# A change to a kernel

A Trainium2 kernel in raw Bass. Each change is traced through the code before it is run; then its result is given, and at the end why.

## The inputs

From the reference program:

~~~python
D_MODEL = 1024
BATCH = 1
SEQ = 256
DEPTH = 2
N_MIXERS = 4
D_FF = 2816
MEM_LEN = 256
X_HEADS = 4
X_HEAD_DIM = 128
X_WIDTH = X_HEADS * X_HEAD_DIM
POOL_WINDOWS = (2, 4, 8, 16)
POOL_GROUPS = len(POOL_WINDOWS)
POOL_GROUP_DIM = D_MODEL // POOL_GROUPS
DIFF_HEAD_DIM = 64
DIFF_HEADS = D_MODEL // (2 * DIFF_HEAD_DIM)
DIFF_QK = DIFF_HEADS * 2 * DIFF_HEAD_DIM
DIFF_V = DIFF_HEADS * 2 * DIFF_HEAD_DIM
Q_BLOCK = 128
MLSTM_HEADS = 4
MLSTM_HEAD_DIM = D_MODEL // MLSTM_HEADS
MLSTM_CONV = 4
MLSTM_CHUNK = 64
GLA_HEADS = 4
GLA_KEY_DIM = D_MODEL // 2 // GLA_HEADS
GLA_VALUE_DIM = D_MODEL // GLA_HEADS
GLA_GATE_RANK = 16
GLA_TAU = 16.0
GLA_CHUNK = 64
NORM_EPS = 1e-6
SUBLN_EPS = 1e-5
POOL_IN = D_MODEL + X_WIDTH
DIFF_IN = 2 * DIFF_QK + DIFF_V + X_WIDTH
MLSTM_IN = 4 * D_MODEL + 2 * MLSTM_HEADS + X_WIDTH
GLA_IN = 2 * GLA_HEADS * GLA_KEY_DIM + 2 * D_MODEL + GLA_GATE_RANK + X_WIDTH
MIX_OUT = D_MODEL + X_WIDTH
DEPTH_2 = 1
N_MEM = 256
NEG_INF = -1e30
def setup_inputs(seed=0):
    out = dict(first_inputs(seed))
    for name, value in second_inputs(seed + 1).items():
        if name != "x":
            out[name + "_2"] = value
    return out
def setup_inputs(seed=0):
    import zlib
    import numpy as np
    out = dict(_drawn_inputs(seed))
    spreads = {}
    factors = {'mem_norm_g': 5.274, 'diff_norm_g': 3.784}
    for name, (base, spread) in spreads.items():
        noise = np.random.default_rng([zlib.crc32(name.encode()), seed]).standard_normal(out[name].shape)
        drawn = base * np.exp(spread * noise) if base else spread * noise
        out[name] = __import__('jax').numpy.asarray(drawn.astype(out[name].dtype))
    for name, factor in factors.items():
        out[name] = (out[name] * factor).astype(out[name].dtype)
    return out
~~~

## The kernel

This version passes the check below. Parts that the changes do not touch are left out, as marked.

~~~python
import math
from contextlib import ExitStack
import numpy as np
import concourse.bass as bass
from concourse import mybir
F32 = mybir.dt.float32
F32R = mybir.dt.float32r
ALU = mybir.AluOpType
ACT = mybir.ActivationFunctionType
AX = mybir.AxisListType
P = 128
D = 1024
S = 256
KT = D // P
# ... lines 15 to 19 left out
RING = 3
# ... lines 21 to 31 left out
GAIN = {name: KT * n for n, name in enumerate(GAINS)}
DIFF_G = KT * len(GAINS)
N_VECS = DIFF_G + 1
TABLES = {}
# ... lines 36 to 42 left out
def tables():
    t = np.zeros((P, N_TABLES), np.float32)
    def put(name, a):
        at, width = TABLES[name]
# ... lines 47 to 83 left out
class Plan:
# ... lines 85 to 90 left out
        self.x_new = 0
# ... lines 92 to 94 left out
        self.stat = 0
# ... lines 96 to 99 left out
        self.y_copied = 0
# ... lines 101 to 106 left out
        self.mem = 0
        self.hn = 0
    def add(self, kind, **k):
        k["kind"] = kind
        self.items.append(k)
        return k
# ... lines 113 to 126 left out
    def statistic(self, of, slot):
        self.add("stat", n=self.stat, of=of, slot=slot)
        self.stat += 1
# ... lines 130 to 138 left out
        it = self.add("prep", gain=gain, resid=resid, first=self.acts, acts_free=self.acts_users,
                      x_new=self.x_new, y=self.y, y_chunk=self.y_chunk, x_turned=self.x_turned, n=self.stat,
                      double=double, wait=wait)
# ... lines 142 to 210 left out
    def project(self, source, col, dest, at, of="x"):
# ... lines 212 to 215 left out
    def project_tokens(self, source, col, dest, at, of="x"):
        for k_half in range(2):
            self.chunk("rows_half", (*source, "half", (k_half, col)), e=self.e, k_half=k_half, dest=dest, at=at,
                       of=of, acts=self.acts if of == "x" else self.mem, free=self.bank_free(2))
# ... lines 220 to 306 left out
        self.pl, self.units, self.which = pl, units, which
        self.squared = self.normed = self.split = 0
# ... lines 309 to 324 left out
def make_plan():
    pl = Plan()
# ... lines 327 to 331 left out
        pl.draining = True
        for step in steps:
            assert step() != "blocked"
        pl.draining = False
# ... lines 336 to 363 left out
    pl.draining = True
    while next(ticks, "end") != "end":
        pass
    pl.draining = False
# ... lines 368 to 376 left out
        pl.tile_at[t] = pl.mixed
# ... lines 378 to 396 left out
    for name, pair in (("q", 0), ("k", 0), ("q", 1), ("v", 0), ("k", 1), ("q", 2), ("k", 2), ("q", 3), ("k", 3),
                       ("v", 2)):
        mine = heads[2 * pair:2 * pair + 2]
        if name == "v":
            pl.project_tokens(w, 2 * D + pair * COLS, "v", pair * COLS)
            pl.ready_v(heads[2 * pair:2 * pair + 4])
        else:
            pl.project(w, {"q": 0, "k": D}[name] + pair * COLS, name, 2 * pair)
# ... lines 405 to 414 left out
    pl.ffn("ffn_w_up", "ffn_w_down", (1, 1), [
        lambda: pl.add("load_mem2_tok", c=pl.c),
        lambda: mem_stat(1),
        lambda: pl.spread("mem")])
    pl.prep("both", 0.5, pl.last_down, double=True)
    w = ("w_in_2", 0)
    moba = [unit_of(h, shape=CAUSAL, table="mask", scale=64 ** -0.5, q=("q", h // 2), k=("k", h // 2),
                    rows=(64 * (h % 2), 64 * (h % 2) + 64), v=("v", 64 * h), v_width=64, out="mix",
                    tile=h // 2, out_row=64 * (h % 2)) for h in range(8)]
    ret = [unit_of(h, shape=CAUSAL, table="decay", scale=1.0, q=("k", 4 + h // 2), k=("k", 6 + h // 2),
                   rows=(64 * (h % 2), 64 * (h % 2) + 64), v=("v", 512 + h * P), out="obuf") for h in range(4)]
    ticks = pl.ticks(moba[0:4] + ret + moba[4:8])
    norms = HeadNorms(pl, ret, "ret")
# ... lines 428 to 433 stand in the diff
    pl.ready(moba[0:4])
    pl.project(w, 1792, "k", 6)
    pl.rope("k", 4, "ret", pl.read - 1)
# ... lines 437 to 447 left out
    pl.add("gate_silu", read=pl.read - 1, at=0)
# ... lines 449 to 451 left out
    pl.add("gate_silu", read=pl.read - 1, at=2)
# ... lines 453 to 499 left out
def lay_out_chunk(inputs, source, out):
    name, idx, how, at = source
# ... lines 502 to 509 left out
        out.reshape(P, 4, 512)[...] = v.transpose(1, 0, 2)
    elif how == "cols":
        v = w.reshape(KT, P, -1)[:, :, at:at + COLS].transpose(1, 0, 2)
        out.reshape(P, KT, COLS)[...] = v
    elif how == "rows":
        v = w[2 * P * at:2 * P * (at + 1)].reshape(2, P, D).transpose(1, 0, 2)
        out.reshape(P, 2, D)[...] = v
    else:
        out.reshape(P, 8, COLS)[...] = w.reshape(8, P, COLS).transpose(1, 0, 2)
def build(nc, A, plan):
    items = plan.items
    N = plan.c
    assert len(plan.chunks) == N
    with ExitStack() as ctx:
        def sb(name, shape, dt=F32):
            return ctx.enter_context(nc.sbuf_tensor(name, shape, dt))
        def sem(name):
            return ctx.enter_context(nc.semaphore(name))
        raw = sb("raw", [P, RAW, CHUNK])
        w_hi = sb("w_hi", [P, RING, CHUNK], F32R)
        w_lo = sb("w_lo", [P, RING, CHUNK], F32R)
        x = sb("x_res", [P, 2, D])
        acts_h = sb("acts_h", [P, KT, S], F32R)
        acts_l = sb("acts_l", [P, KT, S], F32R)
        mix_h = sb("mix_h", [P, 12, S], F32R)
        mix_l = sb("mix_l", [P, 12, S], F32R)
        mem_k = sb("mem_k", [P, KT, S])
        mem_v = sb("mem_v", [P, 2, D])
        work = sb("work", [P, 3 * KT * S])
        obuf = sb("obuf", [P, KT, S])
        sq = sb("sq", [P, KT, S])
        four = sb("four", [P, 4, 512])
# ... lines 542 to 548 stand in the diff
        both_g = sb("both_g", [P, KT])
        tabs = sb("tabs", [P, N_TABLES])
        q_t = work[:, 0:KT * S].rearrange("p (k t) -> p k t", t=S)
        k_t = work[:, KT * S:2 * KT * S].rearrange("p (k t) -> p k t", t=S)
# ... lines 553 to 556 left out
        mem_tok = v_t
# ... lines 558 to 562 left out
        dests = {"q": q_t, "k": k_t, "xq": xq, "rg": xq, "mem_k": mem_k[:]}
        tok_dests = {"v": v_t, "mem_v": mem_v[:]}
        mem_sources = {"mem": k_t, "mem2": obuf[:]}
        mem_base = {"mem": MEM_TILE, "mem2": 4}
# ... lines 567 to 569 left out
        rotated = sq[:, 4:6, :]
        unread = [sq[:, 2 * b:2 * b + 2, :].rearrange("p a b -> p (a b)") for b in range(4)]
        p_slots = [four[:, 0, :], four[:, 1, :], sq[:, 6:8, :].rearrange("p a b -> p (a b)")]
# ... lines 573 to 581 stand in the diff
        lam_prod = masked[:, 1, 0:128].rearrange("p (a b) -> p a b", a=2)
        def table(name):
            at, width = TABLES[name]
            return tabs[:, at:at + width]
        def gain_col(name, kt):
            if name == "both":
                return both_g[:, kt:kt + 1]
            at = GAIN[name] + kt
            return vecs[:, at:at + 1]
        eps_col = {0: table("eps")[:, 0:1], 1: table("eps")[:, 1:2]}
        ident, ones = table("ident"), table("ones")
        acc_bank = [ctx.enter_context(nc.psum_tensor(f"acc{b}", [P, 512], F32)) for b in range(4)]
        prod_bank = [ctx.enter_context(nc.psum_tensor(f"prod{b}", [P, 512], F32)) for b in range(2)]
        aux = ctx.enter_context(nc.psum_tensor("aux", [P, 512], F32))
        o_bank = ctx.enter_context(nc.psum_tensor("o_bank", [P, 2, S], F32))
        acc = [b[:] for b in acc_bank]
        prod_flat = [b[:] for b in prod_bank]
        prod = [b[:].rearrange("p (a b) -> p a b", a=2) for b in prod_bank]
        score = acc[0:2]
        p_turned = acc[2:4]
# ... lines 602 to 606 left out
        lam_loaded = sem("lam_loaded")
        mem_loaded = sem("mem_loaded")
        mem_tok_loaded = sem("mem_tok_loaded")
        gain_row_loaded = sem("gain_row_loaded")
        hi_done = sem("hi_done")
        lo_done = sem("lo_done")
        chunk_used = sem("chunk_used")
# ... lines 614 to 621 left out
        x_new = sem("x_new")
# ... lines 623 to 625 left out
        mem_hi = sem("mem_hi")
        mem_lo = sem("mem_lo")
        y_squared = sem("y_squared")
# ... lines 629 to 636 stand in the diff
        score_done = sem("score_done")
        decayed = sem("decayed")
        max_done = sem("max_done")
# ... lines 640 to 657 left out
        by_name = {"acts_lo": acts_lo, "y_copied": y_copied, "exp_done": exp_done, "decayed": decayed,
# ... lines 659 to 678 left out
        def _(sp):
            weights = A["weights"]
            sp.dma_start(vecs[:], A["vecs"]).then_inc(vecs_loaded, 16)
            sp.dma_start(q_t[:, 0:4], A["x_t"][:, 0:4]).then_inc(xt_loaded[0], 16)
            sp.dma_start(raw[:, 0], weights[0]).then_inc(raw_loaded[0], 16)
            sp.dma_start(q_t[:, 4:8], A["x_t"][:, 4:8]).then_inc(xt_loaded[1], 16)
            sp.dma_start(raw[:, 1], weights[1]).then_inc(raw_loaded[1], 16)
            sp.dma_start(x[:], A["x"]).then_inc(x_loaded, 16)
            sp.dma_start(tabs[:], A["tabs"]).then_inc(tabs_loaded, 16)
# ... lines 688 to 698 left out
            for b in range(4):
                t, cols = piece(b)
                sp.wait_ge(x_new, first + b + 1)
                sp.dma_start(A["out"][:, t, cols], x[:, t, cols]).then_inc(stored, 16)
# ... lines 703 to 716 stand in the diff
                    pool.wait_ge(mixed, it["mixed"])
                    pool.dma_start(obuf[:], A["mem2_t"]).then_inc(mem_loaded, 16)
                elif kind == "second_squares":
                    pool.wait_ge(xf_done, 4)
                    pool.dma_start(grow[:], A["gain_rows"][1]).then_inc(gain_row_loaded, 16)
                elif kind == "post_sums" and it["row"] < 3:
                    pool.wait_ge(y_copied, it["y_copied"] + 4)
                    pool.dma_start(grow[:], A["gain_rows"][it["row"] + 1]).then_inc(gain_row_loaded, 16)
        @block.tensor
        def _(pe):
            seen = {"x": 0, "mem": 0, "mem2": 0}
            pending = []
            def column_passes(out, slot, a, moving_hi, moving_lo, first, last):
                wh, wl = w_hi[:, slot, a:a + P], w_lo[:, slot, a:a + P]
# ... lines 731 to 733 left out
            def token_passes(out, slot, a, still_hi, still_lo, first, last):
                wh, wl = w_hi[:, slot, a:a + 512], w_lo[:, slot, a:a + 512]
# ... lines 736 to 738 left out
            def operand(of):
                if of == "x":
                    return acts_lo, acts_h, acts_l, 0
                return mem_lo, mix_h, mix_l, mem_base[of]
# ... lines 743 to 763 left out
            def columns_chunk(it):
                ready, hi, lo, base = operand(it["of"])
                slot, bank = it["c"] % RING, prod[it["e"] % 2]
# ... lines 767 to 776 left out
                mm.then_inc(chunk_used, 1)
            def tokens_chunk(it):
                of = it["of"]
                ready, hi, lo, base = operand(of)
                slot, k_half = it["c"] % RING, it["k_half"]
# ... lines 782 to 797 left out
                mm.then_inc(chunk_used, 1)
            def down_chunk(it):
                slot = it["c"] % RING
                for b in range(4):
# ... lines 802 to 807 left out
                    if b == 3:
                        mm.then_inc(chunk_used, 1)
# ... lines 810 to 819 left out
            def group_chunk(it):
                pe.wait_ge(acts_lo, it["acts"])
                for g in range(4):
# ... lines 823 to 831 left out
                    mm.then_inc(group_done if g < 3 else chunk_used, 1)
# ... lines 833 to 901 left out
            for it in items:
# ... lines 903 to 936 left out
                elif kind == "spread":
                    pe.wait_ge(rstd_done, it["stat"])
                    reader(pe, it["aux_reader"])
                    for t in range(2):
                        mm = pe.matmul(aux[:, t * P:(t + 1) * P], rstd[it["slot"]][:, t:t + 1].broadcast_to([P, P]),
# ... lines 942 to 945 left out
                elif kind == "rope":
                    pe.wait_ge(prod_read, it["read"])
                    reader(pe, it["aux_reader"])
                    pe.matmul(aux[:], table("perm_" + it["which"]),
                              dests[it["dest"]][:, it["at"]:it["at"] + 2, :].rearrange("p a b -> p (a b)"),
# ... lines 951 to 957 left out
        def _(act):
            state = {"split": 0, "target": RING}
            def split(c):
                act.wait_ge(raw_loaded[c % RAW], 16 * (c // RAW + 1))
                if c >= RING:
                    act.wait_ge(chunk_used, c - RING + 1)
                act.copy(w_hi[:, c % RING], raw[:, c % RAW]).then_inc(hi_done, 1)
            def flush(upto=None):
                upto = state["target"] if upto is None else upto
# ... lines 967 to 975 stand in the diff
                    kt = 2 * bank + i
                    act.activation(acts_h[:, kt], acc[bank][:, i * S:(i + 1) * S], ACT.Copy,
                                   scale=gain_col(it["gain"], kt)).then_inc(acts_hi, 1)
            act.wait_ge(vecs_loaded, 16)
            for it in items:
                kind = it["kind"]
                if kind in ("up", "cols", "rows_half", "down", "group"):
                    flush()
                    if kind == "up" and it["k_half"]:
                        act.wait_ge(rstd_done, it["stat"])
                        for t in range(2):
                            if t:
                                act.wait_ge(chunk_used, it["c"] + 1)
# ... lines 989 to 993 left out
                            act.activation(gate_s[:, t], prod_flat[(it["e"] + t) % 2][:, 0:S], ACT.Silu,
                                           scale=rstd["x"][:, t:t + 1]).then_inc(silu_done, 1)
                    elif kind == "group":
                        for g in range(4):
                            if g < 3:
                                act.wait_ge(group_done, g + 1)
                            else:
                                act.wait_ge(chunk_used, it["c"] + 1)
                            for half in range(2):
                                act.activation(mix_h[:, 2 * g + half], prod[(it["e"] + g) % 2][:, half], ACT.Copy,
                                               scale=gain_col("pool_scale", 2 * g + half)).then_inc(mix_hi, 1)
                    state["target"] = it["c"] + 1 + RING
# ... lines 1006 to 1010 left out
                elif kind == "first_prep":
                    for kt in range(KT):
                        act.wait_ge(xt_loaded[kt // 4], 16)
                        act.activation(acts_h[:, kt], q_t[:, kt], ACT.Copy, scale=gain_col(it["gain"], kt)
                                       ).then_inc(acts_hi, 1)
                        if kt == 3:
                            flush(1)
                    flush(2)
# ... lines 1019 to 1025 stand in the diff
                    flush(state["target"] - 1)
                    act.wait_ge(chunk_used, it["acts_free"])
                    act.wait_ge(acts_lo, it["first"])
# ... lines 1029 to 1041 stand in the diff
                elif kind == "second_squares":
# ... lines 1043 to 1049 stand in the diff
                    for b in range(4):
                        if b < 3:
# ... lines 1052 to 1063 stand in the diff
                    if it["users"]:
                        act.wait_ge(chunk_used, it["users"])
# ... lines 1066 to 1074 stand in the diff
                elif kind == "tick":
                    if it["T"] and it["T"][0]["table"] != "decay":
                        unit, j = it["T"]
                        act.wait_ge(turned, unit["t"])
# ... lines 1079 to 1084 left out
                    if it["S"] and it["S"][0]["table"] != "decay":
# ... lines 1086 to 1089 left out
                        for t, (at, width) in enumerate(unit["shape"]):
                            ins = act.activation(p_slots[j % 3][:, at:at + width], src[:, at:at + width], ACT.Exp,
                                                 bias=small[:, j % 3, 2 + t:3 + t], scale=unit["scale"],
                                                 accum_out=small[:, j % 3, 4 + t:5 + t])
                        ins.then_inc(exp_done, 1)
# ... lines 1095 to 1104 left out
                elif kind == "pool_split":
                    act.wait_ge(chunk_used, it["acts_free"])
# ... lines 1107 to 1110 left out
                elif kind == "head_squares":
# ... lines 1112 to 1114 left out
                    act.activation(hn_sq, obuf[:, 2 * pair:2 * pair + 2], ACT.Square).then_inc(hn_squared, 1)
                elif kind == "head_norm":
                    act.wait_ge(aux_done, it["aux"] + 1)
                    act.activation(hn_root.rearrange("p a b -> p (a b)"), aux[:], ACT.Sqrt,
                                   bias=eps_col[1 if it["which"] == "diff" else 0],
                                   scale=1.0 / P).then_inc(hn_rooted, 1)
# ... lines 1121 to 1125 left out
                elif kind == "gate_silu":
                    act.wait_ge(prod_read, it["read"])
                    act.activation(xq[:, it["at"]:it["at"] + 2], xq[:, it["at"]:it["at"] + 2],
                                   ACT.Silu).then_inc(gated, 1)
                elif kind == "lambda":
                    act.wait_ge(lam_part, 1)
# ... lines 1132 to 1138 stand in the diff
                                  ALU.subtract).then_inc(lo_done, 1)
            def flush(upto=None):
                upto = state["target"] if upto is None else upto
                while state["split"] < min(upto, N):
                    split(state["split"])
                    state["split"] += 1
            def own(ins):
# ... lines 1146 to 1156 stand in the diff
                    kt = 2 * bank + i
                    dve.scalar_tensor_tensor(out=acts_l[:, kt], in0=acc[bank][:, i * S:(i + 1) * S],
                                             scalar=gain_col(it["gain"], kt), in1=acts_h[:, kt].bitcast(F32),
                                             op0=ALU.mult, op1=ALU.subtract).then_inc(acts_lo, 1)
            def add_piece(it, b):
                t, cols = piece(b)
                if it["resid"] == "post":
                    dve.scalar_tensor_tensor(out=x[:, t, cols], in0=ybuf[:, t, cols], scalar=rstd["y"][:, t:t + 1],
                                             in1=x[:, t, cols], op0=ALU.mult, op1=ALU.add).then_inc(x_new, 1)
# ... lines 1166 to 1168 left out
                else:
                    dve.wait_ge(chunk_used, it["y_chunk"])
                dve.scalar_tensor_tensor(out=x[:, t, cols], in0=acc[b], scalar=it["resid"], in1=x[:, t, cols],
                                         op0=ALU.mult, op1=ALU.add).then_inc(x_new, 1)
            def weights(it):
# ... lines 1174 to 1176 left out
                if unit["table"] == "decay":
# ... lines 1178 to 1180 left out
                    dve.tensor_tensor(p[:, 0:S], score[j % 2][:, 0:S], d, ALU.mult)
                    dve.tensor_tensor(p[:, S:S + P], score[j % 2][:, S:S + P], d[:, 0:P],
                                      ALU.mult).then_inc(decayed, 1)
                else:
                    dve.wait_ge(exp_done, unit["max_n"][comp])
                    own(dve.reciprocal(small[:, j % 3, 6:8], small[:, j % 3, 4:6]))
                    if comp == 0:
                        for t, (at, width) in enumerate(unit["shape"]):
                            ins = dve.tensor_scalar(p[:, at:at + width], p[:, at:at + width],
                                                    small[:, j % 3, 6 + t:7 + t], None, ALU.mult)
                        if last:
                            ins.then_inc(weights_done, 1)
                        else:
                            own(ins)
                    else:
                        own(dve.tensor_scalar(small[:, j % 3, 6:8], small[:, j % 3, 6:8], lam[:, 8:9], None,
                                              ALU.mult))
                        for t, (at, width) in enumerate(unit["shape"]):
                            ins = dve.scalar_tensor_tensor(
# ... lines 1200 to 1202 left out
                        ins.then_inc(weights_done, 1)
            def tick(it):
                if it["S"] and it["S"][0]["table"] != "decay":
# ... lines 1206 to 1208 left out
                    if unit["shape"] is not FULL:
                        slope = 1.0 if unit["slope"] is None else unit["slope"] / unit["scale"]
                        own(dve.scalar_tensor_tensor(out=masked[:, j % 2, :], in0=table(unit["table"]), scalar=slope,
                                                     in1=src[:, 0:384], op0=ALU.mult, op1=ALU.add))
                        src = masked[:, j % 2, :]
                    for t, (at, width) in enumerate(unit["shape"]):
                        ins = dve.tensor_reduce(small[:, j % 3, t:t + 1], src[:, at:at + width], AX.X, ALU.max,
                                                negate=True)
                    own(ins)
                    dve.tensor_scalar(small[:, j % 3, 2:4], small[:, j % 3, 0:2], unit["scale"], None,
                                      ALU.mult).then_inc(max_done, 1)
                if it["V"] and it["V"][0]["out"] == "mix":
# ... lines 1221 to 1223 left out
                    for n in range(unit["out_tiles"]):
                        ins = dve.tensor_tensor(mix_l[r0:r1, unit["tile"] + n], o_bank[r0:r1, n],
                                                mix_h[r0:r1, unit["tile"] + n].bitcast(F32), ALU.subtract)
                        ins.then_inc(mixed, 1)
            dve.wait_ge(vecs_loaded, 16)
            own(dve.tensor_tensor(both_g[:], vecs[:, GAIN["final_norm_g"]:GAIN["final_norm_g"] + KT],
                                  vecs[:, GAIN["g_pre_mix"]:GAIN["g_pre_mix"] + KT], ALU.mult))
            for it in items:
                kind = it["kind"]
                if kind in ("up", "cols", "rows_half", "down", "group"):
                    flush()
# ... lines 1235 to 1240 stand in the diff
                                dve.wait_ge(aux_done, it["turned"])
                            dve.scalar_tensor_tensor(
                                out=mid_tok[m % 2][:, t], in0=prod_flat[(it["e"] + t) % 2][:, S:2 * S],
# ... lines 1244 to 1249 stand in the diff
                            else:
                                dve.wait_ge(half_done, it["half"])
                            dve.tensor_scalar(tok_dests[it["dest"]][:, t, it["at"]:it["at"] + 512],
                                              prod_flat[(it["e"] + t) % 2],
                                              rstd["x" if it["of"] == "x" else "mem"][:, t:t + 1], None,
                                              ALU.mult).then_inc(prod_read, 1)
                    elif kind == "cols":
                        dve.wait_ge(rb_done, it["rb"])
                        dve.wait_ge(chunk_used, c + 1)
                        if it["dest"] == "u":
                            out = padded[:, it["at"]:it["at"] + 2, PAD:PAD + S]
                        else:
                            out = dests[it["dest"]][:, it["at"]:it["at"] + 2]
                        dve.tensor_tensor(out, prod[it["e"] % 2],
                                          bcast(rb_of["x" if it["of"] == "x" else "mem"], 2),
                                          ALU.mult).then_inc(prod_read, 1)
                    elif kind == "group":
                        for g in range(4):
                            for half in range(2):
                                tile = 2 * g + half
                                dve.wait_ge(mix_hi, it["mix_hi"] + 2 * g + 2)
                                dve.scalar_tensor_tensor(
                                    out=mix_l[:, tile], in0=prod[(it["e"] + g) % 2][:, half],
                                    scalar=gain_col("pool_scale", tile), in1=mix_h[:, tile].bitcast(F32),
                                    op0=ALU.mult, op1=ALU.subtract).then_inc(mixed, 1)
                    state["target"] = c + 1 + RING
# ... lines 1276 to 1282 left out
                elif kind == "first_prep":
                    for kt in range(KT):
                        dve.wait_ge(acts_hi, kt + 1)
                        dve.scalar_tensor_tensor(out=acts_l[:, kt], in0=q_t[:, kt], scalar=gain_col(it["gain"], kt),
                                                 in1=acts_h[:, kt].bitcast(F32), op0=ALU.mult, op1=ALU.subtract
                                                 ).then_inc(acts_lo, 1)
                        if kt == 3:
                            flush(1)
# ... lines 1291 to 1296 stand in the diff
                        lo_pair(it, 1)
                    else:
                        for b in range(3):
                            add_piece(it, b)
                        lo_pair(it, 0)
# ... lines 1302 to 1308 stand in the diff
                    dve.wait_ge(gain_row_loaded, 16)
                    dve.wait_ge(x_turned, it["x_turned"])
                    for b in range(4):
                        t, cols = piece(b)
                        dve.tensor_tensor(x[:, t, cols], x[:, t, cols], grow[:, cols], ALU.mult).then_inc(xf_done, 1)
                elif kind == "post_sums":
                    dve.wait_ge(gain_row_loaded, 16 * (it["row"] + 1))
                    for b in range(4):
                        t, cols = piece(b)
                        dve.wait_ge(y_squared, it["y_copied"] + b + 1)
                        dve.tensor_tensor(ybuf[:, t, cols], acc[b], grow[:, cols], ALU.mult).then_inc(y_copied, 1)
                elif kind == "mem_prep":
                    for n, (kt, tile) in enumerate(zip(it["kts"], it["tiles"])):
                        dve.wait_ge(mem_hi, it["first"] + n + 1)
# ... lines 1323 to 1349 stand in the diff
                                                 scalar=rstd["y"][:, t:t + 1], in1=x[:, t, cols], op0=ALU.mult,
                                                 op1=ALU.add).then_inc(x_new, 1)
                elif kind == "lambda":
                    dve.wait_ge(lam_loaded, 16)
                    own(dve.tensor_tensor(lam_prod, lamb[:, :, 0], lamb[:, :, 1], ALU.mult))
                    dve.tensor_reduce(lam[:, 0:2], lam_prod, AX.X, ALU.add).then_inc(lam_part, 1)
                    dve.wait_ge(lam_part, 2)
                    own(dve.tensor_tensor(lam[:, 4:5], lam[:, 3:4], lam[:, 2:3], ALU.subtract))
                    own(dve.tensor_scalar(lam[:, 8:9], lam[:, 4:5], -LAM_INIT, None, ALU.add))
                    own(dve.tensor_scalar(lam[:, 9:10], vecs[:, DIFF_G:DIFF_G + 1], 1.0 - LAM_INIT, None,
                                          ALU.mult))
# ... lines 1361 to 1364 left out
                elif kind == "rope":
                    dve.wait_ge(aux_done, it["aux"] + 1)
                    t = dests[it["dest"]][:, it["at"]:it["at"] + 2]
                    rot = rotated
                    own(dve.tensor_tensor(rot, aux[:].rearrange("p (a b) -> p a b", a=2),
                                          bcast(table("sin_" + it["which"]), 2), ALU.mult))
                    own(dve.tensor_tensor(t, t, bcast(table("cos_" + it["which"]), 2), ALU.mult))
                    dve.tensor_tensor(t, t, rot, ALU.add).then_inc(roped, 1)
# ... lines 1373 to 1403 left out
                elif kind == "head_norm":
# ... lines 1405 to 1409 left out
                    if it["which"] == "diff":
                        dve.scalar_tensor_tensor(out=hn_on, in0=src, scalar=lam[:, 9:10], in1=r, op0=ALU.mult,
                                                 op1=ALU.mult).then_inc(hn_scaled, 1)
# ... lines 1413 to 1420 left out
                        tile = HN_TILE[it["which"]] + 2 * pair + n
# ... lines 1422 to 1424 left out
def number(plan):
    plan.score_reader, plan.o_reader, plan.squares = {}, {}, {}
    aux_reader = None
    late_readers = []
    n = dict(acc_turned=0, decay=0, o_copied=0, rope=0, max=0, turned=0, o_hi=0, mix_hi=0, mixed=0, hn=0, half=0,
             row=0, squared=0)
    last_stat = {}
    mid_aux = {}
    spreads = [it for it in plan.items if it["kind"] == "spread"]
    for it in plan.items:
        kind = it["kind"]
        if kind == "tick":
            if it["S"]:
                unit, comp, j = it["S"]
                if unit["table"] != "decay":
                    n["max"] += 1
                    unit.setdefault("max_n", {})[comp] = n["max"]
                    plan.score_reader[j] = ("exp_done", n["max"])
                else:
                    n["decay"] += 1
                    unit["d"] = n["decay"]
                    plan.score_reader[j] = ("decayed", n["decay"])
                if j in plan.late_steps:
                    late_readers = late_readers[-1:] + [plan.score_reader[j]]
# ... lines 1449 to 1455 left out
            if it["V"]:
                unit = it["V"][0]
                if unit["out"] == "mix":
# ... lines 1459 to 1461 left out
                    plan.o_reader[unit["u"]] = ("mixed", n["mixed"])
                else:
                    n["o_copied"] += 1
                    plan.o_reader[unit["u"]] = ("o_copied", n["o_copied"])
        elif kind == "stat":
# ... lines 1467 to 1472 stand in the diff
        elif kind == "turn_mid":
            mid_aux[it["m"]] = it["aux"] + 1
            it["aux_reader"], aux_reader = aux_reader, ("mid_lo", it["m"] + 1)
# ... lines 1476 to 1482 left out
        elif kind == "post_sums":
            n["row"] += 1
            it["row"] = n["row"]
# ... lines 1486 to 1500 left out
        elif kind == "cols":
            slot = "x" if it["of"] == "x" else "mem"
            it["rb"] = next(s["n"] + 1 for s in spreads if s["slot"] == slot and s["stat"] >= last_stat[slot])
        elif kind == "down":
            it["t"] = n["acc_turned"]
        if kind in ("up", "rows_half"):
# ... lines 1507 to 1514 stand in the diff
        if kind in ("cols", "rows_half", "group", "up"):
            it["late_readers"], late_readers = late_readers, []
    assert n["mixed"] == plan.mixed
def kernel(**inputs):
# ... lines 1519 to 1521 left out
    plan = make_plan()
    number(plan)
    weights = np.empty((plan.c, P, CHUNK), np.float32)
    for n, source in enumerate(plan.chunks):
        lay_out_chunk(inputs, source, weights[n])
    g = inputs["norm_g"]
    gains = {f"norm_g{i}{j}": g[i, j] for i in range(2) for j in range(3)}
    gains.update(mem_norm_g=inputs["mem_norm_g"], pool_scale=inputs["pool_scale"][0],
                 final_norm_g=inputs["final_norm_g"])
# ... lines 1531 to 1535 left out
    rows = np.ascontiguousarray(np.broadcast_to(rows[:, None, :], (4, P, D)))
    arrays = {"x_t": features_first(inputs["x"]), "x": tokens_first(inputs["x"]),
              "mem_t": features_first(inputs["mem"]), "mem": tokens_first(inputs["mem"]),
# ... lines 1539 to 1542 left out
    A = {k: nc.dram_tensor(f"in_{k}_dram", a.shape, F32, kind="ExternalInput").ap() for k, a in arrays.items()}
    A["out"] = nc.dram_tensor("out_dram", (P, 2, D), F32, kind="ExternalOutput").ap()
# ... lines 1545 to 1548 left out
~~~

## The check

Each version is built for the chip and then run in the instruction-level simulator with its race detector on. The run must end, and the outputs must be finite and agree with the reference within bounds. A version can fail by a data race, a semaphore race, a deadlock, NaN or inf, wrong values, a read of memory that it has not written, or a refusal by the build. The simulator fills memory that was never written with NaN and refuses most reads of bytes that still belong to an earlier tile.

## Change 1, to the kernel above

~~~diff
--- before.py
+++ after.py
@@ -428,6 +428,7 @@
     pl.project(w, 0, "q", 0)
     pl.spread("x")
     pl.project(w, 512, "k", 0)
+    pl.add("scale_x", stat=pl.stat)
     pl.rope("q", 0, "moba", pl.read - 1)
     pl.project(w, 1536, "k", 4)
     pl.rope("k", 0, "moba", pl.read - 1)
@@ -542,7 +543,7 @@
         masked = sb("masked", [P, 2, 384])
         grow = sb("grow", [P, D])
         rb = sb("rb", [P, 2, S])
-        stats = sb("stats", [P, 16])
+        stats = sb("stats", [P, 22])
         small = sb("small", [P, 3, 8])
         lam = sb("lam", [P, 12])
         vecs = sb("vecs", [P, N_VECS])
@@ -573,9 +574,10 @@
         pt_slots = [four[:, 2, :], four[:, 3, :]]
         gate_s = four[:, 0, :].rearrange("p (t f) -> p t f", t=2)
         mid_tok = [four[:, 1 + n, :].rearrange("p (t f) -> p t f", t=2) for n in range(2)]
-        ss = stats[:, 0:4].rearrange("p (t h) -> p t h", t=2)
+        ss = [stats[:, at:at + 4].rearrange("p (t h) -> p t h", t=2) for at in (0, 18)]
         ms = stats[:, 4:6]
         root = stats[:, 6:8]
+        minus_half = stats[:, 16:18]
         rstd = {"x": stats[:, 8:10], "mem": stats[:, 10:12], "one": stats[:, 12:14], "y": stats[:, 14:16]}
         rb_of = {"x": rb[:, 0], "mem": rb[:, 1]}
         lamb = masked[:, 0, 0:256].rearrange("p (a b c) -> p a b c", a=2, b=2)
@@ -629,8 +631,7 @@
         y_copied = sem("y_copied")
         xf_done = sem("xf_done")
         squared = sem("squared")
-        ms_done = sem("ms_done")
-        rooted = sem("rooted")
+        pool_step = sem("pool_step")
         rstd_done = sem("rstd_done")
         rb_done = sem("rb_done")
         aux_done = sem("aux_done")
@@ -703,14 +704,39 @@
             sp.wait_ge(stored, 64)
         @block.gpsimd
         def _(pool):
-            pool.wait_ge(chunk_used, 1)
-            pool.dma_start(lamb, A["lambda"]).then_inc(lam_loaded, 16)
-            pool.dma_start(k_t, A["mem_t"]).then_inc(mem_loaded, 16)
-            pool.dma_start(mem_tok, A["mem"]).then_inc(mem_tok_loaded, 16)
-            pool.dma_start(grow[:], A["gain_rows"][0]).then_inc(gain_row_loaded, 16)
+            state = {"own": 0}
+            def own(ins):
+                ins.then_inc(pool_step, 1)
+                state["own"] += 1
+                pool.wait_ge(pool_step, state["own"])
+            def statistic(it):
+                n, r = it["n"], rstd[it["slot"]]
+                if it["of"] == "y":
+                    pool.wait_ge(y_squared, it["y_squared"])
+                else:
+                    pool.wait_ge(squared, plan.squares[n])
+                own(pool.tensor_tensor(ms, ss[n % 2][:, :, 0], ss[n % 2][:, :, 1], ALU.add))
+                if it["of"] == "xf":
+                    own(pool.tensor_tensor(ms, ms, rstd["one"], ALU.mult))
+                    own(pool.tensor_tensor(ms, ms, rstd["one"], ALU.mult))
+                own(pool.tensor_scalar(root, ms, 1.0 / D, 1e-6, ALU.mult, ALU.add))
+                if it["of"] == "xf":
+                    own(pool.tensor_tensor(root, root, minus_half, ALU.pow))
+                    pool.tensor_tensor(r, root, rstd["one"], ALU.mult).then_inc(rstd_done, 1)
+                else:
+                    pool.tensor_tensor(r, root, minus_half, ALU.pow).then_inc(rstd_done, 1)
+            own(pool.memset(minus_half, -0.5))
             for it in items:
                 kind = it["kind"]
-                if kind == "load_mem2_tok":
+                if kind == "stat":
+                    statistic(it)
+                    if it["n"] == 0:
+                        pool.wait_ge(chunk_used, 1)
+                        pool.dma_start(lamb, A["lambda"]).then_inc(lam_loaded, 16)
+                        pool.dma_start(k_t, A["mem_t"]).then_inc(mem_loaded, 16)
+                        pool.dma_start(mem_tok, A["mem"]).then_inc(mem_tok_loaded, 16)
+                        pool.dma_start(grow[:], A["gain_rows"][0]).then_inc(gain_row_loaded, 16)
+                elif kind == "load_mem2_tok":
                     pool.wait_ge(chunk_used, it["c"])
                     pool.dma_start(mem_tok, A["mem2"]).then_inc(mem_tok_loaded, 16)
                 elif kind == "load_mem2":
@@ -967,9 +993,11 @@
                 while state["split"] < min(upto, N):
                     split(state["split"])
                     state["split"] += 1
-            def square(source, b):
+            def square(source, b, n):
                 t, cols = piece(b)
-                return act.activation(unread[b], source, ACT.Square, accum_out=ss[:, t, b // 2:b // 2 + 1])
+                if b == 0 and n >= 2:
+                    act.wait_ge(rstd_done, n - 1)
+                return act.activation(unread[b], source, ACT.Square, accum_out=ss[n % 2][:, t, b // 2:b // 2 + 1])
             def acts_pair(it, bank):
                 act.wait_ge(x_turned, it["x_turned"] + bank + 1)
                 for i in range(2):
@@ -1019,7 +1047,7 @@
                     act.wait_ge(x_loaded, 16)
                     for b in range(4):
                         t, cols = piece(b)
-                        ins = square(x[:, t, cols], b)
+                        ins = square(x[:, t, cols], b, 0)
                     ins.then_inc(squared, 1)
                     act.wait_ge(tabs_loaded, 16)
                 elif kind == "prep":
@@ -1029,13 +1057,13 @@
                     for b in (0, 1):
                         act.wait_ge(x_new, it["x_new"] + b + 1)
                         t, cols = piece(b)
-                        square(x[:, t, cols], b)
+                        square(x[:, t, cols], b, it["n"])
                     acts_pair(it, 0)
                     acts_pair(it, 1)
                     for b in (2, 3):
                         act.wait_ge(x_new, it["x_new"] + b + 1)
                         t, cols = piece(b)
-                        ins = square(x[:, t, cols], b)
+                        ins = square(x[:, t, cols], b, it["n"])
                     ins.then_inc(squared, 1)
                     acts_pair(it, 2)
                     acts_pair(it, 3)
@@ -1043,7 +1071,7 @@
                     for b in range(4):
                         act.wait_ge(xf_done, b + 1)
                         t, cols = piece(b)
-                        ins = square(x[:, t, cols], b)
+                        ins = square(x[:, t, cols], b, it["n"])
                     ins.then_inc(squared, 1)
                 elif kind == "post_sums":
                     flush(state["target"] - 1)
@@ -1052,12 +1080,12 @@
                             act.wait_ge(acc_done, it["y"] + b - 2)
                         else:
                             act.wait_ge(chunk_used, it["y_chunk"])
-                        square(acc[b], b).then_inc(y_squared, 1)
+                        square(acc[b], b, it["n"]).then_inc(y_squared, 1)
                 elif kind == "mem_squares":
                     act.wait_ge(mem_tok_loaded, 16 * (it["which"] + 1))
                     for b in range(4):
                         t, cols = piece(b)
-                        ins = square(mem_tok[:, t, cols], b)
+                        ins = square(mem_tok[:, t, cols], b, it["n"])
                     ins.then_inc(squared, 1)
                 elif kind == "mem_prep":
                     act.wait_ge(mem_loaded, 16 if it["source"] == "mem" else 32)
@@ -1066,9 +1094,6 @@
                     for kt, tile in zip(it["kts"], it["tiles"]):
                         act.activation(mix_h[:, tile], mem_sources[it["source"]][:, kt], ACT.Copy,
                                        scale=gain_col(it["gain"], kt)).then_inc(mem_hi, 1)
-                elif kind == "stat":
-                    act.wait_ge(ms_done, it["n"] + 1)
-                    act.activation(root, ms, ACT.Sqrt, bias=eps_col[0], scale=1.0 / D).then_inc(rooted, 1)
                 elif kind == "spread":
                     act.wait_ge(aux_done, it["aux"] + 1)
                     act.copy(rb_of[it["slot"]], aux[:, 0:S]).then_inc(rb_done, 1)
@@ -1132,7 +1157,7 @@
                     act.activation(lam[:, 2:4], lam[:, 0:2], ACT.Exp).then_inc(lam_part, 1)
         @block.vector
         def _(dve):
-            state = {"split": 0, "target": RING, "own": 0, "ms": 0}
+            state = {"split": 0, "target": RING, "own": 0}
             def split(c):
                 dve.wait_ge(hi_done, c + 1)
                 dve.tensor_tensor(w_lo[:, c % RING], raw[:, c % RAW], w_hi[:, c % RING].bitcast(F32),
@@ -1146,11 +1171,6 @@
                 ins.then_inc(dve_step, 1)
                 state["own"] += 1
                 dve.wait_ge(dve_step, state["own"])
-            def mean_square(n):
-                if plan.squares[n]:
-                    dve.wait_ge(squared, plan.squares[n])
-                dve.tensor_tensor(ms, ss[:, :, 0], ss[:, :, 1], ALU.add).then_inc(ms_done, 1)
-                state["ms"] = n + 1
             def lo_pair(it, bank):
                 dve.wait_ge(acts_hi, it["first"] + 2 * bank + 2)
                 for i in range(2):
@@ -1235,6 +1255,7 @@
                     c = it["c"]
                     if kind == "up" and it["k_half"]:
                         m = it["m"]
+                        dve.wait_ge(rstd_done, it["stat"])
                         for t in range(2):
                             dve.wait_ge(silu_done, 2 * m + t + 1)
                             if m >= 2 and t == 0:
@@ -1244,6 +1265,7 @@
                                 scalar=rstd["x"][:, t:t + 1], in1=gate_s[:, t], op0=ALU.mult, op1=ALU.mult
                             ).then_inc(mid_done, 1)
                     elif kind == "rows_half" and it["k_half"]:
+                        dve.wait_ge(rstd_done, it["stat"])
                         for t in range(2):
                             if t:
                                 dve.wait_ge(chunk_used, c + 1)
@@ -1291,6 +1313,7 @@
                     flush(2)
                 elif kind == "prep":
                     if it["resid"] == "post":
+                        dve.wait_ge(rstd_done, it["n"])
                         for b in range(4):
                             add_piece(it, b)
                         lo_pair(it, 0)
@@ -1302,7 +1325,6 @@
                         lo_pair(it, 1)
                         add_piece(it, 3)
                     flush(state["target"] - 1)
-                    mean_square(it["n"])
                     lo_pair(it, 2)
                     lo_pair(it, 3)
                 elif kind == "second_squares":
@@ -1323,27 +1345,14 @@
                         dve.scalar_tensor_tensor(out=mix_l[:, tile], in0=mem_sources[it["source"]][:, kt],
                                                  scalar=gain_col(it["gain"], kt), in1=mix_h[:, tile].bitcast(F32),
                                                  op0=ALU.mult, op1=ALU.subtract).then_inc(mem_lo, 1)
-                elif kind == "stat":
-                    r = rstd[it["slot"]]
-                    if it["of"] == "xf":
-                        dve.wait_ge(squared, plan.squares[it["n"]])
-                        own(dve.tensor_tensor(ms, ss[:, :, 0], ss[:, :, 1], ALU.add))
-                        own(dve.tensor_tensor(ms, ms, rstd["one"], ALU.mult))
-                        dve.tensor_tensor(ms, ms, rstd["one"], ALU.mult).then_inc(ms_done, 1)
-                        dve.wait_ge(rooted, it["n"] + 1)
-                        own(dve.reciprocal(r, root))
-                        dve.tensor_tensor(r, r, rstd["one"], ALU.mult).then_inc(rstd_done, 1)
-                        dve.wait_ge(rstd_done, it["n"] + 1)
-                        for t in range(2):
-                            ins = dve.tensor_scalar(x[:, t], x[:, t], rstd["one"][:, t:t + 1], None, ALU.mult)
-                        own(ins)
-                    else:
-                        if state["ms"] <= it["n"]:
-                            mean_square(it["n"])
-                        dve.wait_ge(rooted, it["n"] + 1)
-                        dve.reciprocal(r, root).then_inc(rstd_done, 1)
-                        dve.wait_ge(rstd_done, it["n"] + 1)
+                elif kind == "scale_x":
+                    dve.wait_ge(xf_done, 4)
+                    dve.wait_ge(rstd_done, it["stat"])
+                    for t in range(2):
+                        ins = dve.tensor_scalar(x[:, t], x[:, t], rstd["one"][:, t:t + 1], None, ALU.mult)
+                    own(ins)
                 elif kind == "store":
+                    dve.wait_ge(rstd_done, plan.stat)
                     for b in range(4):
                         t, cols = piece(b)
                         dve.scalar_tensor_tensor(out=x[:, t, cols], in0=ybuf[:, t, cols],
@@ -1467,6 +1476,8 @@
             last_stat[it["slot"]] = it["n"] + 1
             if it["of"] != "y":
                 n["squared"] += 1
+            else:
+                it["y_squared"] = 4 * n["row"]
             plan.squares[it["n"]] = n["squared"] if it["of"] != "y" else None
         elif kind == "spread":
             it["aux_reader"], aux_reader = aux_reader, ("rb_done", it["n"] + 1)
@@ -1507,8 +1518,8 @@
             if it["k_half"]:
                 n["half"] += 1
                 it["half"] = n["half"]
+            it["stat"] = last_stat["x" if it["of"] == "x" else "mem"]
             if kind == "up":
-                it["stat"] = last_stat["x"]
                 if it["k_half"] and it["m"] >= 2:
                     it["turned"] = mid_aux[it["m"] - 2]
         it["late_readers"] = []
~~~

### Trace

1. Inventory, in diff order.
- The plan gains an item `scale_x` with `stat=pl.stat`, after the chunk for `k` 0.
- `stats` grows from 16 to 22 columns. `ss` becomes two views, 0:4 and 18:22, and `minus_half` takes 16:18.
- `ms_done` and `rooted` go, and `pool_step` comes.
- GpSimd gets `own`, `statistic` and a memset. Its first four DMAs move behind statistic 0.
- ACT `square` takes `n`, picks `ss[n % 2]` and waits `rstd_done` at b 0. The ACT square root goes.
- DVE loses `mean_square` and the `stat` branch. It gains `rstd_done` waits in `up`, `rows_half`, post `prep` and `store`, plus the `scale_x` branch.
- `number` sets `y_squared` and gives `rows_half` a `stat`.

2. Are the new columns disjoint and written before they are read? The ranges are ss0 0-3, ms 4-5, root 6-7, the rstd slots 8-15, minus_half 16-17 and ss1 18-21, which makes 22. The growth is 24 bytes per partition. Four pieces fill all four cells of an `ss` view. `own(pool.memset(minus_half, -0.5))` completes before any pow. No cell is read unwritten.

3. Are the GpSimd operands legal? Every one is SBUF, F32 and [P, 2], and none is in PSUM. The PSUM squares of `post_sums` are still done by ACT with `accum_out` into SBUF. The Trainium skill does not say whether GpSimd offers `pow` as a tensor-tensor operation, so some build risk stays. The base is mean plus 1e-6, hence positive, so an accepted pow gives a finite value.

4. Arithmetic. Ordinary case: ms = ss0+ss1, root = ms/D + 1e-6, r = root^-0.5. The old path was Sqrt(ms/D + eps) followed by a reciprocal, with the same value. Case `xf`: ms is multiplied twice by `rstd["one"]`, then pow, then times `rstd["one"]`. That repeats the removed DVE formula.

5. Same-engine hazards on GpSimd. Each intermediate is closed by `own`. The last write of r is not. Suppose statistic k writes "one" and k+1 is `xf`. Statistic k+1 first runs `own(... ms ...)`, then reads "one". The wait covers a later instruction than the write of "one". The skill's GPSIMD page has each core start instruction N+1 only after finishing its share of N, and completion needs all eight cores. So when `pool_step` arrives, "one" has landed on every core. The same wait protects `root` from being rewritten under the unclosed pow.

6. Is `ss` reused safely? n=0 and n=1 use different views and need no wait. At n=2, b=0, ACT waits `rstd_done` >= 1, so statistic 0 has read view 0. At n=5 it waits 4, so statistics 0 to 3 are done, and 3 is the last user of view 1. At the last n it waits n-1, which covers n-2. Later pieces follow on ACT's FIFO queue. The view matches provided each squares item carries the number of its own statistic. `prep` shows `n=self.stat`; the lines adding `post_sums`, `second_squares` and `mem_squares` are left out.

7. Does GpSimd read finished squares? For x, mem and xf it waits `squared` >= `plan.squares[n]`, and only the fourth square increments. ACT is FIFO, so the earlier three are covered. For y, row 1 gives 4, row 2 gives 8 and row 3 gives 12, and each post square increments `y_squared` once. The counts agree, since `n["row"]` rises at the `post_sums` item before its statistic.

8. Could GpSimd overwrite `rstd["x"]` while old readers remain? Old DVE readers precede `add_piece`, which raises `x_new`. ACT squares wait `x_new`, then raise `squared`, which GpSimd awaits. Old ACT readers precede those squares in the queue. The PE read in `spread` raises `aux_done`, which ACT awaits before its copy. For "y", the DVE residual reads raise `x_new`, and ACT has passed that before a later post square. For "mem", the second `mem_squares` comes many preps after the first layer's reads. These chains also cover `rb`, whose refill was formerly held back by DVE's own statistic.

9. What did DVE's removed wait on `squared` protect? One thing is `second_squares`, which rewrites x while ACT prep squares may still read it. DVE runs `lo_pair(it, 3)` first, which waits `acts_hi` at first+8. ACT raises that in `acts_pair(it, 3)`, issued after all four squares. FIFO completion puts the reads first. PE's reads are closed by `x_turned`.

10. The second protected region is `sq`, where ACT dumps squares and DVE writes `rotated`. Rope on DVE waits `aux_done`. PE's rope waits `reader`, and DVE column chunks wait `rb_done`, raised by ACT after those squares. The overwrite is ordered. `mem_tok` shares `v_t`: later DVE v chunks now wait `rstd_done`, behind the memory squares.

11. New DVE reads of r. `rows_half` waits `last_stat` of its slot, and so does `up`. Post `prep` with number n waits `rstd_done` >= n, covering statistic n-1, the y one. `store` waits `plan.stat`, the total. Only `statistic` increments `rstd_done`, once per item, so no wait has mixed sources. `number` now reads `it["of"]` for `up`. The `up` item lines are left out; the DVE code gives it the same half-and-bank form as `rows_half`, but its key is unseen.

12. Moving `scale_x`. From `xf_done` 4 until it runs, x is read by ACT's second squares. `pl.stat` then includes the xf statistic, and its `rstd_done` follows those squares. It waits `xf_done` for DVE's own writes. `own(ins)` closes both halves before the next residual add, and the next layer's x readers wait `x_new`. Only "one", long written, is used as scalar. The x value is right.

13. Can the in-order GpSimd queue deadlock? Statistic 0 needs `squared` 1, from ACT first squares that wait only on loads and first work. Then `chunk_used` 1 follows, which needs no statistic. At `second_squares` GpSimd waits `xf_done` 4; DVE needs `gain_row_loaded` 16, issued after statistic 0. At `post_sums` it waits `y_copied`+4; DVE waits `y_squared`, and ACT waits `rstd_done` n-1, an earlier item. Then the y statistic runs, and DVE prep proceeds. `load_mem2_tok` waits chunks already planned, whose statistics are earlier items. No wait points forward.

14. The moved DMAs are later than before, and their users wait `lam_loaded`, `mem_loaded`, `mem_tok_loaded` and `gain_row_loaded`. The refill of `grow` waits `xf_done` 4 or all four `y_copied`. Nothing loses its guard.

15. Weighing. No printed line yields a certain fault. The riskiest new access is GpSimd's write of `rstd["x"]` beside DVE and ACT readers, closed by `pool.wait_ge(squared, plan.squares[n])` behind `x_new`. Remaining doubts are pow on GpSimd and the unseen keys `n` and `of`. The forecast is that the version should pass.

Verdict before the run: it passes the check (chance of passing: 80 in 100).

### Result

The version failed with a data race.

~~~text
RaceCondition: Single-core race (core 0)
READ(work) without proper synchronization with prior op WRITE(work) which is DVE instruction #961, but this READ is only synchronized with DVE instructions through #960.
Prior Instruction I-12297 : DVE TensorTensor wait:S[y_squared]>=9 out=[dt.float32@work_set+4096:[[6144, 128], [1, 512]]] in=[dt.float32@acc0_set:[[512, 128], [1, 512]], dt.float32@grow_set:[[1024, 128], [1, 512]]] op=AluOpType.mult  update:S[y_copied]++1
Current Instruction I-12305 : DVE TensorScalarPtr wait:S[rstd_done]>=15 out=[dt.float32@x_res_set:[[2048, 128], [1, 512]]] in=[dt.float32@work_set+4096:[[6144, 128], [1, 512]], dt.float32@stats_set+14:[[22, 128], [1, 1]], dt.float32@x_res_set:[[2048, 128], [1, 512]]] op0=AluOpType.mult reverse0=False op1=AluOpType.add reverse1=False apply_transpose=False is_tensor_scalar_addr=False is_scalar_tensor_tensor=True is_tensor_tensor_scan=False negate_second_output=False  update:S[x_new]++1
~~~

## Trying a fix

I-12305 reads `ybuf` (work+4096) and `rstd["y"]` (stats+14) after `rstd_done` 15; I-12297, DVE #961, wrote that `ybuf` piece after `y_squared` 9. Counts 9 to 12 belong to row 3, the last `post_sums`, so the reader is `store`. Formerly DVE's y `stat` raised `rstd_done` behind those writes and waited for it. The change gives that increment to GpSimd, whose `statistic` waits only `y_squared`, raised by ACT before each copy. Rows 1 and 2 stay covered because GpSimd waits `y_copied` + 4 before refilling `grow`; row 3 has no refill, hence only #960. A repair must supply completion of all four writes. One wait at the end of DVE's `post_sums` uses printed counts and serves both `store` and post `prep`.

~~~diff
--- before.py
+++ after.py
@@ -1340,4 +1340,5 @@
                         dve.wait_ge(y_squared, it["y_copied"] + b + 1)
                         dve.tensor_tensor(ybuf[:, t, cols], acc[b], grow[:, cols], ALU.mult).then_inc(y_copied, 1)
+                    dve.wait_ge(y_copied, it["y_copied"] + 4)
                 elif kind == "mem_prep":
                     for n, (kt, tile) in enumerate(zip(it["kts"], it["tiles"])):
~~~

For row 3 the new wait is for 8 + 4 = 12, which covers all four `ybuf` writes before `store` reads any. Its increments come from DVE instructions already issued, so it adds no circular wait, space or count. The reported read lies in the final `store`, so little work remains in which a second race could be hidden. The values from GpSimd's `pow` have not yet been compared, and that is the main remaining doubt. Chance of passing: 91 in 100.

The patched version passed the check.

The run confirms that the added wait closes the race, and that `pow` on GpSimd builds and gives values within bounds; it was not run on a chip. The patch cures the fault and keeps the whole change. It gives up a little freedom: rows 1 and 2, already ordered by GpSimd's wait, now wait as well. A wait in `store` alone is another place, untested. Naming `store` as the reader rests on the left-out order of the items.

## Why change 1 failed

The deciding rule is that program order on one engine does not make a read after a write safe: it needs a wait or an explicit drain that covers the writer's completion, the wait being on the writer itself or on a later instruction that completes after it. The race message applies it, and the Trainium skill's VectorE page ("DVE Perf Modes") states its first half for DVE: the DRAIN after each op does not make a same-engine read after a write safe. Before the change, the wait that DVE made on its own reciprocal protected these lines.

Chip harm is unclear. That page measured stale reads between consecutive DVE ops and none after one intervening op. Here at least three ops separate each write from its read. Not run on a chip.

The trace in hindsight. Step 11 went wrong. It closed "`store` waits `plan.stat`, the total" by looking only at who writes r, and never asked who writes the other operand, `in0=ybuf[:, t, cols]`. It noted that only `statistic` now increments `rstd_done`, but not that a wait on it therefore no longer covers DVE's own writes by itself.

Steps 9 and 10 examined only the removed wait on `squared`; step 12 saw the `xf_done` wait guard DVE's own writes of x. No step listed all the DVE writes covered by the removed pair `dve.reciprocal(r, root).then_inc(rstd_done, 1)` and `dve.wait_ge(rstd_done, it["n"] + 1)`.

Step 13 also said without limit that at `post_sums` GpSimd "waits `y_copied`+4". The printed branch reads `kind == "post_sums" and it["row"] < 3`, so row 3 skips it. Following rows 1 to 3 through that branch would have shown the last `ybuf` write tied to nothing before `store`. Step 14's claim about the `grow` refill holds, since row 3 has no refill.

Step 15 found no certain fault in the printed lines, although the `post_sums` and `store` branches show the unguarded write and read. Its two remaining doubts were not the cause: the patched version passed with `pow` and the unseen keys as they were.

To carry over. When a semaphore's increment moves to another engine, list every earlier write of the waiting engine that its old self-wait covered, and find what now orders each one that a later instruction still depends on, running the last trip separately where a guard such as `row < 3` drops an incidental link.
